# A change to a kernel

A Trainium2 kernel in raw Bass for eight cores. Each change is traced through the code before it is run; then its result is given, and at the end why.

## The inputs

From the reference program:

~~~python
D_MODEL = 1024
BATCH = 4
SEQ = 4096
DEPTH = 1
DEC_BATCH = 16
DEC_SEQ = 16
PAST_LEN = 4096
CHUNK = 64
D_MIX = D_MODEL
D_POOL = D_MIX // 2
D_CONV = D_MIX - D_POOL
POOL_WINDOWS = (2, 4, 8, 16)
N_POOL_GROUPS = len(POOL_WINDOWS)
POOL_GROUP = D_POOL // N_POOL_GROUPS
POOL_HIST = max(POOL_WINDOWS) - 1
CONV_WIDTH = 31
CONV_HIST = CONV_WIDTH - 1
D_IN = 2 * D_POOL + 3 * D_CONV
RMS_EPS = 1e-6
LN_EPS = 1e-5
kernel_name = "hymba_pool_conformer_stream"
def setup_inputs(seed: int = 0) -> dict:
    key = jax.random.key(seed)
    ks = jax.random.split(key, 16)
    f32 = jnp.float32
    nrm = lambda k, s: jax.random.normal(k, s, f32)
    return {
        'x_prompt': nrm(ks[0], (BATCH, SEQ, D_MODEL)),
        'x_sample': nrm(ks[1], (DEC_BATCH, DEC_SEQ, D_MODEL)),
        'cache_pool': nrm(ks[2], (DEPTH, DEC_BATCH, POOL_HIST, D_POOL)),
        'cache_conv': 0.5 * nrm(ks[3], (DEPTH, DEC_BATCH, CONV_HIST, D_CONV)),
        'norm_g': 1.0 + 0.05 * nrm(ks[4], (DEPTH, D_MODEL)),
        'w_in': nrm(ks[5], (DEPTH, D_MODEL, D_IN)) * D_MODEL ** -0.5,
        'pool_mix': nrm(ks[6], (DEPTH, N_POOL_GROUPS, POOL_GROUP, POOL_GROUP)) * POOL_GROUP ** -0.5,
        'pool_scale': 1.0 + 0.1 * nrm(ks[7], (DEPTH, D_POOL)),
        'dw_w': nrm(ks[8], (DEPTH, CONV_WIDTH, D_CONV)) * CONV_WIDTH ** -0.5,
        'dw_b': 0.02 * nrm(ks[9], (DEPTH, D_CONV)),
        'ln_g': 1.0 + 0.05 * nrm(ks[10], (DEPTH, D_CONV)),
        'ln_b': 0.02 * nrm(ks[11], (DEPTH, D_CONV)),
        'pw_w': nrm(ks[12], (DEPTH, D_CONV, D_CONV)) * D_CONV ** -0.5,
        'pw_b': 0.02 * nrm(ks[13], (DEPTH, D_CONV)),
        'w_out': nrm(ks[14], (DEPTH, D_MIX, D_MODEL)) * D_MIX ** -0.5,
        'final_g': 1.0 + 0.05 * nrm(ks[15], (D_MODEL,)),
    }
~~~

## The kernel

This version passes the check below. Parts that the changes do not touch are left out, as marked.

~~~python
import functools
from contextlib import ExitStack
import numpy as np
import concourse.bass as bass
import concourse.mybir as mybir
from concourse.bass_utils import run_bass_kernel_spmd
F32 = mybir.dt.float32
BF16 = mybir.dt.bfloat16
ALU = mybir.AluOpType
AF = mybir.ActivationFunctionType
class Sched:
    def __init__(self, nc):
        self.nc = nc
        self.ops = []
        self.last_w = {}
        self.readers = {}
        self.last_dma = {}
        self.cur_batch = {}
        self.batch_last = {}
        self.over = []
    def op(self, eng, fn, reads=(), writes=(), dma=None, batch=None):
        idx = len(self.ops)
        deps = set()
        for k in reads:
            if k in self.last_w:
                deps.add(self.last_w[k])
        for k in writes:
            if k in self.last_w:
                deps.add(self.last_w[k])
            deps.update(self.readers.get(k, ()))
            if k not in self.last_w:
                for new, olds in self.over:
                    if k.startswith(new):
                        for old in olds:
                            if old in self.last_w:
                                deps.add(self.last_w[old])
                            deps.update(self.readers.get(old, ()))
        same_batch = (batch is not None and self.cur_batch.get(dma) == batch)
        if dma is not None and dma in self.last_dma and not same_batch:
            deps.add(self.last_dma[dma])
        deps.discard(idx)
        self.ops.append(dict(eng=eng, fn=fn, deps=deps, dma=dma, batch=batch))
        if batch is not None:
            self.cur_batch[dma] = batch
            self.batch_last[(dma, batch)] = idx
        if dma is not None:
            self.last_dma[dma] = idx
        for k in writes:
            self.last_w[k] = idx
            self.readers[k] = set()
        for k in reads:
            self.readers.setdefault(k, set()).add(idx)
        return idx
    def emit(self, stack):
# ... lines 55 to 67 left out
        for i, o in enumerate(ops):
            need = {}
            for d in o['deps']:
                if ops[d]['batch'] is not None:
                    if o['batch'] == ops[d]['batch'] and o['dma'] == ops[d]['dma']:
                        continue
                    d = self.batch_last[(ops[d]['dma'], ops[d]['batch'])]
                sd = ops[d]['stream']
                if sd == 'pe' and o['eng'] == 'pe' and o['dma'] is None:
                    continue
                if sd not in need or pos[d] > pos[need[sd]]:
# ... lines 79 to 98 left out
        for st in cnt:
            nm = ('d_' + st[1]) if isinstance(st, tuple) else ('e_' + st)
            sems[st] = stack.enter_context(nc.semaphore(nm))
        nwait = 0
        for i, o in enumerate(ops):
            e = engs[o['eng']]
            ws = list(o['waits'])
            attach = ws.pop() if (ws and o['fn'] is not None) else None
            for d in ws:
                e.wait_ge(sems[ops[d]['stream']], val[d])
# ... lines 109 to 120 left out
NPH = 16
NQ = 4
TAU = 128
VT = 130
UT = 129
WINS = (2, 4, 8, 16)
NTAP = 31
NG = 64
GCH = 8
NCHUNK = 8
EPS_RMS = 1e-6
EPS_LN = 1e-5
NPP = 153
NHG = 4
NXA = 8
def build_program():
    nc = bass.Bass("TRN2", target_bir_lowering=False)
    def din(name, shape):
        return nc.dram_tensor(name, list(shape), F32, kind="ExternalInput").ap()
    def dout(name, shape):
        return nc.dram_tensor(name, list(shape), F32, kind="ExternalOutput").ap()
# ... lines 142 to 151 left out
    rows_d = din("rows", (1, 512))
    wt_d = din("wtab", (128, NCHUNK, 384))
    pp_d = din("pp", (128, NPP))
    id_d = din("ident", (128, 128))
# ... lines 156 to 158 left out
    vd_d = nc.dram_tensor("vdram", [NQ, 512, 4 * VT], BF16, kind="Internal").ap()
    base = (nc.sbuf_base + 63) // 64 * 64
    top = nc.sbuf_usable_end
    with ExitStack() as st:
        def at(off, name, shape, dt):
            n = 1
            for s_ in shape[1:]:
                n *= s_
            n *= 2 if dt == BF16 else 4
            off = (off + 31) // 32 * 32
            assert base + off + n <= top, (name, base + off + n, top)
            return nc.alloc_sbuf_tensor_at(name, list(shape), dt, offset=base + off), off + n
# ... lines 171 to 178 left out
        z_vs = o
        VS, o = at(o, "VS", (128, NG, VT), BF16)
        STG = {}
        for i, m in enumerate((8, 9, 10, 11)):
            STG[m], z = at(16384 + 4096 * i, "STG%d" % m, (128, 1024), F32)
        for i, m in enumerate((0, 4, 1, 5)):
            STG[m], z = at(z_win + 24576 + 4096 * i, "STG%d" % m, (128, 1024), F32)
        for i, m in enumerate((2, 6, 3, 7)):
            STG[m], z = at(z_vs + 4096 * i, "STG%d" % m, (128, 1024), F32)
        MIXC = [None, None]
        MIXC[0], z = at(z_vs, "MIXC0", (128, 4, 512), BF16)
        MIXC[1], z = at(z, "MIXC1", (128, 4, 512), BF16)
        assert z <= o
        z_u = o
        U, o = at(o, "U", (128, 4, NPH, UT), F32)
        CO, z = at(z_u, "CO", (128, NPH, 512), F32)
        assert z <= o
        z_a = o
        XA = []
        for k in range(4):
            t, o = at(o, "XA%d" % k, (128, 1024), F32)
            XA.append(t)
        HG = []
        for k in range(NHG):
            t, o = at(o, "HG%d" % k, (128, 1024), BF16)
            HG.append(t)
        THH, o = at(o, "THH", (128, 4, 64), F32)
        SGPH, o = at(o, "SGPH", (128, 4, 32), F32)
        PRODS, o = at(o, "PRODS", (128, 2, 16, NTAP), F32)
        PSA, o = at(o, "PSA", (128, 2, 32), F32)
        ONE, o = at(o, "ONE", (1, 128), F32)
        PSB, o = at(o, "PSB", (128, 2, 32), F32)
        PL, z = at(z_a, "PL", (128, 4, NPH, TAU), BF16)
        z_p = z
        PA, z = at(z, "PA", (128, NPH, UT), F32)
        PB, z = at(z, "PB", (128, NPH, UT), F32)
        o = max(o, z)
        SGC = [None, None]
        SGC[0], z = at(z_p, "SGC0", (128, 4, 512), F32)
        SGC[1], z = at(z, "SGC1", (128, 4, 512), F32)
        assert z <= o
        z_v = o
        VST = [None, None]
        VST[0], o = at(o, "VST0", (128, 4, 4, VT), BF16)
        VST[1], o = at(o, "VST1", (128, 4, 4, VT), BF16)
        TH = [None, None]
        TH[0], o = at(o, "TH0", (128, 512), F32)
        TH[1], o = at(o, "TH1", (128, 512), F32)
        SGP = [None] * 4
        SGP[2], z = at(z_v, "SGP2", (128, 512), F32)
        SGP[3], z = at(z, "SGP3", (128, 512), F32)
        SGP[0], z = at(o - 4096, "SGP0", (128, 512), F32)
        SGP[1], z = at(z, "SGP1", (128, 512), F32)
        assert z <= o
        LNOT, z = at(z_v, "LNOT", (128, 4, 512), BF16)
        LNZH, z = at(z, "LNZH", (32, 512), F32)
        ST, z = at(z, "ST", (128, 540), F32)
        assert z <= o - 4096
        assert z <= o
        z_w = o
        WT = [None] * 4
        for k in range(3):
            WT[k], o = at(o, "WT%d" % k, (128, 24, 128), BF16)
        z = z_w
        for k in range(4, NXA):
            t, z = at(z, "XA%d" % k, (128, 1024), F32)
            XA.append(t)
        XR = [None] * 4
        z = z_w
        for k in range(4):
            XR[k], z = at(z, "XR%d" % k, (128, 1024), F32)
        assert z <= o
        GB, z = at(o, "GB", (128, 1024), F32)
        WT[3], o = at(o, "WT3", (128, 24, 128), BF16)
        WTAB = [None, None]
        WTAB[0], o = at(o, "WTAB0", (128, 24, 16), F32)
        WTAB[1], o = at(o, "WTAB1", (128, 24, 16), F32)
        FGB, z = at(z_win + 24576, "FGB", (128, 1024), F32)
        ID32, o = at(o, "ID32", (128, 128), F32)
        IDB, o = at(o, "IDB", (128, 128), BF16)
        PP, o = at(o, "PP", (128, NPP), F32)
        o = (o + 31) // 32 * 32
        NEGH, o = at(o, "NEGH", (128, 4), F32)
        STAT, o = at(o, "STAT", (128, 72), F32)
        BNS, o = at(o, "BNS", (128, 17, 6), F32)
        MV, o = at(o, "MV", (128, 17, 2), F32)
        RLN, o = at(o, "RLN", (128, 17), F32)
        NMR, o = at(o, "NMR", (128, 17), F32)
        o = (o + 31) // 32 * 32
        IOT, o = at(o, "IOT", (128, 16), F32)
        CNT, o = at(o, "CNT", (128, 16), F32)
        INV, o = at(o, "INV", (128, 4, 16), F32)
        T16, o = at(o, "T16", (128, 16), F32)
        V32T, o = at(o, "V32T", (128, 4, 32), F32)
        VH, o = at(o, "VH", (128, 4, 16, 2), BF16)
        XH, o = at(o, "XH", (64, 1024), F32)
        HTH, o = at(o, "HTH", (128, 8, 64), BF16)
        US, o = at(o, "US", (128, 4, 2, 32), F32)
        VS32, o = at(o, "VS32", (128, 4, 2, 48), F32)
        PLS, o = at(o, "PLS", (128, 4, 32), BF16)
        PMW, o = at(o, "PMW", (128, 4, 128), BF16)
        z = 2048
        SGCH, o = at(o, "SGCH", (128, 4, 32), F32)
        COS, o = at(o, "COS", (128, 4, 32), F32)
        MIXPH, o = at(o, "MIXPH", (128, 4, 32), BF16)
        MIXCH, z = at(z, "MIXCH", (128, 4, 32), BF16)
        LNOTH, z = at(z, "LNOTH", (128, 4, 32), BF16)
        o_end = o
        PSB_ = [st.enter_context(nc.psum_tensor("PS%d" % s, [128, 512], F32)) for s in range(8)]
        PSH = [p.bitcast(BF16)[:] for p in PSB_]
        S = Sched(nc)
        k_win = ['WIN%d' % m for m in range(12)]
        k_u = ['U%dq%d' % (c, q) for c in range(4) for q in range(4)] + ['U%dh' % c for c in range(4)]
        k_a = ['XA%d' % k for k in range(NXA)] + ['HG%d' % k for k in range(NHG)] + ['PSA', 'PSB', 'PRS', 'ONE'] + \
            ['THH%d' % c for c in range(4)] + ['SGPH%d' % c for c in range(4)]
        k_v = ['VST%dc%d' % (s, c) for s in range(2) for c in range(4)] + ['VST0h', 'VST1h', 'TH0', 'TH1']
        k_w = ['WT%d_%d' % (s, j) for s in range(4) for j in range(8)]
        k_v0 = ['VST0c%d' % c for c in range(4)] + ['VST0h']
        k_v1 = ['VST1c%d' % c for c in range(4)] + ['VST1h']
        k_h0 = ['HT%d' % p for p in range(4)]
        for p in range(8, 16):
            S.over.append(('HT%d' % p, ['STG%d' % m for m in (8, 9, 10, 11)]))
        for m in (12, 16):
            S.over.append(('WIN%d' % m, ['STG%d' % i for i in (0, 4, 1, 5)]))
        for q in range(4):
            S.over.append(('VS%d' % q, ['STG%d' % i for i in (2, 6, 3, 7)]))
        for new, olds in (
                ('WOUT', k_win), ('PWW', k_win), ('DWB', k_win),
                ('MIXC', ['VS%d' % q for q in range(4)]), ('CO', k_u),
                ('PL', k_a), ('PA', k_a), ('PB', k_a), ('SGC', ['PA', 'PB']),
                ('SGP0', ['TH0']), ('SGP1', ['TH1']), ('SGP2', k_v0), ('SGP3', k_v0),
                ('LNOT', k_v0 + ['SGP2', 'SGP3']), ('LNZH', k_v0 + k_v1), ('XR', k_w),
                ('WT0_', ['XA%d' % k for k in range(4, NXA)]), ('WT1_', ['XA%d' % k for k in range(4, NXA)]),
                ('WT2_', ['XA%d' % k for k in range(4, NXA)]), ('WT3_', ['GB']), ('STO', k_v1),
                ('FGB', ['WIN12']),
                ('JUNKB', k_h0),
                ('MIXCH', k_h0), ('THLNO', k_h0), ('T16', [])):
            S.over.append((new, olds))
        held = set()
        cnt = dict(ps=0, hg=0, th=0, sgp=0, lt=0)
        def psum():
            while cnt['ps'] % 8 in held:
                cnt['ps'] += 1
            i = cnt['ps'] % 8
            cnt['ps'] += 1
            return i, 'PS%d' % i
        def r3(ap, a):
            return ap.rearrange("p (a b) -> p a b", a=a)
        def load(dst, src, key, chan, eng='sp', extra=()):
            S.op(eng, lambda e: e.dma_start(out=dst, in_=src), writes=[key] + list(extra), dma=chan)
        def act(out, in_, func, reads, writes, **kw):
            S.op('act', lambda e: e.activation(out=out, in_=in_, func=func, **kw), reads=reads, writes=writes)
        def tt(out, a, b, op, reads, writes, eng='dve'):
            S.op(eng, lambda e: e.tensor_tensor(out=out, in0=a, in1=b, op=op), reads=reads, writes=writes)
        def ts(out, a, s1, op0, reads, writes, s2=None, op1=None, eng='dve'):
            if op1 is None:
                S.op(eng, lambda e: e.tensor_scalar(out=out, in0=a, scalar1=s1, scalar2=None, op0=op0),
                     reads=reads, writes=writes)
            else:
                S.op(eng, lambda e: e.tensor_scalar(out=out, in0=a, scalar1=s1, scalar2=s2, op0=op0, op1=op1),
                     reads=reads, writes=writes)
        def stt(out, a, s, b, op0, op1, reads, writes):
            S.op('dve', lambda e: e.scalar_tensor_tensor(out=out, in0=a, scalar=s, in1=b, op0=op0, op1=op1),
                 reads=reads, writes=writes)
        def mm(out, lhsT, rhs, start, stop, reads, writes):
            S.op('pe', lambda e: e.matmul(out, lhsT=lhsT, rhs=rhs, start=start, stop=stop),
                 reads=reads, writes=writes)
        def tr(out, in_, ident, reads, writes):
            S.op('pe', lambda e: e.transpose(out=out, in_=in_, identity=ident), reads=reads, writes=writes)
        MU, MVB, MVA, MGP, MGC = 8, 0, 4, 12, 16
        wkey = {}
        def load_win(lo, hi, chan):
            for m in range(lo, hi):
                wkey[m] = 'WIN%d' % lo
            S.op('pool', lambda e: e.dma_start(out=WIN[:, lo:hi, :],
                                               in_=win_d[:, lo:hi].rearrange("p m k c -> p m (k c)")),
                 writes=['WIN%d' % lo], dma=chan)
        def stage_win(m, eng):
            load(STG[m][:], win_d[:, m].rearrange("p k c -> p (k c)"), 'STG%d' % m, 'w%d' % m, eng)
        def cast_win(m, eng):
            wkey[m] = 'WIN%d' % m
            S.op(eng, lambda e: e.tensor_copy(out=WIN[:, m, :], in_=STG[m][:]), reads=['STG%d' % m],
                 writes=['WIN%d' % m])
        def wk(m, k):
            return WIN[:, m, k * 128:(k + 1) * 128]
        xt_d = xp_d.rearrange("(t p) d -> p t d", p=NPH)
        def load_x(p, eng='sp'):
            s = p % NXA
            load(XA[s][:], xt_d[p], 'XA%d' % s, 'xa%d' % s, eng)
        def gain():
            S.op('dve', lambda e: e.memset(ONE[:], 1.0), writes=['ONE'])
            for hf in range(2):
                b, bk = psum()
                mm(PSB_[b][:], ONE[:], XH[0:1, hf * 512:(hf + 1) * 512], True, True, ['ONE', 'GROW'], [bk])
                S.op('dve', lambda e, b=b, hf=hf: e.tensor_copy(out=GB[:, hf * 512:(hf + 1) * 512], in_=PSB_[b][:]),
                     reads=[bk], writes=['GB'])
        hg_of = {}
        def stat(i, kind):
            c = i * 4 + kind
            return STAT[:, c:c + 1], 'ST%d' % c
        def rms(i, xt, xk, a, npart, junk, junkk):
            ss, ssk = stat(i, a)
            rs, rsk = stat(i, a + 1)
            S.op('act', lambda e: e.activation(out=junk, in_=xt, func=AF.Square, scale=1.0 / 32.0,
                                               accum_out=ss[0:npart, :]),
                 reads=[xk, 'STAT'], writes=[ssk, junkk])
            ts(ss[0:npart, :], ss[0:npart, :], EPS_RMS, ALU.add, [ssk], [ssk])
            tt(rs[0:npart, :], ss[0:npart, :], NEGH[0:npart, 0:1], ALU.pow, [ssk, 'NEGH', 'STAT'], [rsk], eng='pool')
            return rs, rsk
        def pre(p):
            n = 64 if p == 'h' else 128
            i = 16 if p == 'h' else p
            xt = XH[0:64, :] if p == 'h' else XA[p % NXA][:]
            xk = 'XH' if p == 'h' else 'XA%d' % (p % NXA)
            h = cnt['hg'] % NHG
            cnt['hg'] += 1
            rs, rsk = rms(i, xt, xk, 0, n, HG[h][0:n, :], 'HG%d' % h)
            hg_of[p] = h
            stt(HG[h][0:n, :], xt, rs[0:n, :], GB[0:n, :], ALU.mult, ALU.mult, [xk, rsk, 'GB'], ['HG%d' % h])
        def trans(p):
            n = 64 if p == 'h' else 128
            h = hg_of[p]
            b, bk = psum()
            for k in range(8):
                tr(PSH[b][:, k * n:(k + 1) * n], HG[h][0:n, k * 128:(k + 1) * 128], IDB[0:n, 0:n],
                   ['HG%d' % h, 'IDB'], [bk])
            if p == 'h':
                act(HTH[:], r3(PSH[b][:, 0:512], 8), AF.Copy, [bk], ['HTH'])
            else:
                q, pq = p // 4, p % 4
                act(HT[:, q, :, pq * 128:(pq + 1) * 128], r3(PSH[b], 8), AF.Copy, [bk], ['HT%d' % p])
        def proj(q, m):
            b, bk = psum()
            if q == 'h':
                n = 64 if m < 12 else 32
                for k in range(8):
                    mm(PSB_[b][:, 0:n], wk(m, k), HTH[:, k, 0:n], k == 0, k == 7, [wkey[m], 'HTH'], [bk])
            else:
                hk = ['HT%d' % (4 * q + j) for j in range(4)]
                for k in range(8):
                    mm(PSB_[b][:], wk(m, k), HT[:, q, k, :], k == 0, k == 7, [wkey[m]] + hk, [bk])
            return PSB_[b], bk
        def u_unit(q, c):
            acc, bk = proj(q, MU + c)
            if q == 'h':
                act(US[:, c, :, 16:32], r3(acc[:, 0:32], 2), AF.Copy, [bk], ['USn%d' % c])
                act(U[:, c, :, 0:1], acc[:, 32:64].rearrange("p (a b) -> p a b", b=2)[:, :, 1:2], AF.Copy,
                    [bk], ['U%dh' % c])
            else:
                act(U[:, c, 4 * q:4 * q + 4, 1:UT], r3(acc[:], 4), AF.Copy, [bk], ['U%dq%d' % (c, q)])
        def u_tiles(q):
            bs = [psum() for _ in range(4)]
            held.update(b for b, _ in bs)
            def tile(j, cs=(0, 1, 2, 3)):
                for c in cs:
                    for k in range(8):
                        mm(PSB_[bs[c][0]][:, j * 128:(j + 1) * 128], wk(MU + c, k),
                           HT[:, q, k, j * 128:(j + 1) * 128], k == 0, k == 7, [wkey[MU + c], 'HT%d' % (4 * q + j)],
                           [bs[c][1]])
            def out():
                for c in range(4):
                    act(U[:, c, 4 * q:4 * q + 4, 1:UT], r3(PSB_[bs[c][0]][:], 4), AF.Copy, [bs[c][1]],
                        ['U%dq%d' % (c, q)])
                    held.discard(bs[c][0])
            return tile, out
        def v_unit(q, c):
            acc, bk = proj(q, MVB + c)
            if q == 'h':
                act(THH[:, c, :], acc[:, 0:64], AF.Tanh, [bk], ['THH%d' % c], scale=0.5)
                acc2, bk2 = proj(q, MVA + c)
                stt(VS32[:, c, :, 32:48], r3(THH[:, c, 0:32], 2), 1.0, r3(acc2[:, 0:32], 2), ALU.add, ALU.mult,
                    [bk2, 'THH%d' % c], ['VSn%d' % c])
                stt(VH[:, c, :, :], THH[:, c, 32:64].rearrange("p (a b) -> p a b", b=2), 1.0,
                    acc2[:, 32:64].rearrange("p (a b) -> p a b", b=2), ALU.add, ALU.mult,
                    [bk2, 'THH%d' % c], ['VH%d' % c])
                return
            t = cnt['th'] % 2
            cnt['th'] += 1
            act(TH[t][:], acc[:], AF.Tanh, [bk], ['TH%d' % t], scale=0.5)
            acc2, bk2 = proj(q, MVA + c)
            s = q % 2
            th3, ac3 = r3(TH[t][:], 4), r3(acc2[:], 4)
            stt(VST[s][:, c, :, 2:VT], th3, 1.0, ac3, ALU.add, ALU.mult, [bk2, 'TH%d' % t], ['VST%dc%d' % (s, c)])
            v32 = V32T[:, c, :].rearrange("p (t a) -> p a t", t=2)[:, 4 * q:4 * q + 4, :]
            stt(v32, th3[:, :, 126:128], 1.0, ac3[:, :, 126:128], ALU.add, ALU.mult,
                [bk2, 'TH%d' % t], ['V32T%d_%d' % (q, c)])
        def v_halo(q):
            s = q % 2
            S.op('pool', lambda e: e.tensor_copy(out=VST[s][:, :, :, 0:2], in_=VH[:, :, 4 * q:4 * q + 4, :]),
                 reads=['VH%d' % c for c in range(4)], writes=['VST%dh' % s])
        def v_shuffle(q):
            s = q % 2
            S.op('sp', lambda e: e.dma_start(
                out=vd_d[q].rearrange("(c p) x -> p c x", p=128), in_=VST[s][:].rearrange("p c a x -> p c (a x)")),
                reads=['VST%dc%d' % (s, c) for c in range(4)] + ['VST%dh' % s], writes=['VD%d' % q], dma='vw%d' % s)
            S.op('sp', lambda e: e.dma_start(
                out=VS[32 * q:32 * q + 32, :, :],
                in_=vd_d[q].rearrange("(g j) (a x) -> (j a) g x", j=8, a=4)),
                reads=['VD%d' % q], writes=['VS%d' % q], dma='vr%d' % s)
        def add(out, a, b, rd, wr):
            tt(out, a, b, ALU.add, rd, wr)
        def pool_init():
            for t, k in ((PA, 'PA'), (PB, 'PB')):
                S.op('dve', lambda e, t=t: e.memset(t[:, :, 0:1], 0.0), writes=[k])
        def pool_group(c):
            uk = ['U%dq%d' % (c, q) for q in range(4)] + ['U%dh' % c]
            u3 = U[:, c]
            bufs = [(PA[:], 'PA'), (PB[:], 'PB')]
            items = []
            src, sk = u3, uk
            k = 1
            def level(dst, dk, src, sk, k):
                add(dst[:, k:16, :], src[:, k:16, :], src[:, 0:16 - k, :], sk, [dk])
                add(dst[:, 0:k, 1:UT], src[:, 0:k, 1:UT], src[:, 16 - k:16, 0:TAU], sk, [dk])
            def last(src, sk):
                stt(PL[:, c, :, :], src[:, :, 1:UT], 1.0 / WINS[c], u3[:, :, 1:UT], ALU.mult, ALU.subtract,
                    sk + uk, ['PL%d' % c])
                tt(T16[:], src[:, :, 1:2].rearrange("p a b -> p (a b)"), INV[:, c, :], ALU.mult,
                   sk + ['INV%d' % c], ['T16'])
                tt(PL[:, c, :, 0:1].rearrange("p a b -> p (a b)"), T16[:],
                   u3[:, :, 1:2].rearrange("p a b -> p (a b)"), ALU.subtract, ['T16'] + uk, ['PL%d' % c])
            n = 0
            while k < WINS[c]:
                dst, dk = bufs[n % 2]
                n += 1
                items.append(functools.partial(level, dst, dk, src, sk, k))
                src, sk = dst, [dk]
                k *= 2
            items.append(functools.partial(last, src, sk))
            return items
        def pool_sample():
            for m, w in enumerate(WINS):
                uk = ['USn%d' % m, 'USh%d' % m]
                us = US[:, m]
                src, sk = us, uk
                bufs = [(PSA, 'PSA'), (PSB, 'PSB')]
                k = 1
                n = 0
                lo = 16 - (w - 1)
                while k < w:
                    dst, dk = bufs[n % 2]
                    n += 1
                    lo += k
                    add(dst[:, :, lo:32], src[:, :, lo:32], src[:, :, lo - k:32 - k], sk, [dk])
                    src, sk = dst, [dk]
                    k *= 2
                assert lo == 16
                stt(r3(PLS[:, m, :], 2), src[:, :, 16:32], 1.0 / w, us[:, :, 16:32], ALU.mult, ALU.subtract,
                    sk + uk, ['PLS%d' % m])
        def gp_unit(q, c):
            acc, bk = proj(q, MGP + c)
            b, pk = psum()
            if q == 'h':
                act(SGPH[:, c, :], acc[:, 0:32], AF.Silu, [bk], ['SGPH%d' % c])
                mm(PSB_[b][:, 0:32], PMW[:, c, :], PLS[:, c, :], True, True, ['PMW', 'PLS%d' % c], [pk])
                stt(MIXPH[:, c, :], PSB_[b][:, 0:32], PP[:, c:c + 1], SGPH[:, c, :], ALU.mult, ALU.mult,
                    [pk, 'PP', 'SGPH%d' % c], ['MIXPH%d' % c])
                return
            s = cnt['sgp'] % 4
            cnt['sgp'] += 1
            act(SGP[s][:], acc[:], AF.Silu, [bk], ['SGP%d' % s])
            plq = PL[:, c, 4 * q:4 * q + 4, :].rearrange("p a b -> p (a b)")
            mm(PSB_[b][:], PMW[:, c, :], plq, True, True, ['PMW', 'PL%d' % c], [pk])
            stt(plq, PSB_[b][:], PP[:, c:c + 1], SGP[s][:], ALU.mult, ALU.mult,
                [pk, 'PP', 'SGP%d' % s], ['MIXP%d_%d' % (q, c)])
        def load_wt(ch):
            load(WTAB[ch % 2][:].rearrange("p a b -> p (a b)"), wt_d[:, ch, :], 'WTAB%d' % (ch % 2),
                 'wtab%d' % (ch % 2))
        def build_wt(ch, js=range(8)):
            s = ch % 4
            for j in js:
                act(WT[s][:, :, j * 16:(j + 1) * 16], WTAB[ch % 2][:], AF.Copy, ['PP', 'WTAB%d' % (ch % 2)],
                    ['WT%d_%d' % (s, j)], scale=PP[:, 13 + j:14 + j])
            if 7 in js and ch + 2 < NCHUNK:
                load_wt(ch + 2)
        vsk = ['VS%d' % q for q in range(4)]
        def conv_chunk(ch):
            s = ch % 4
            for hf in range(2):
                b, bk = psum()
                for gl in range(4):
                    g = ch * 8 + hf * 4 + gl
                    for bb in range(3):
                        mm(PSB_[b][:, gl * 128:(gl + 1) * 128], VS[:, g, 2 - bb:2 - bb + 128],
                           WT[s][:, (hf * 4 + gl) * 3 + bb, :], bb == 0, bb == 2,
                           vsk + ['WT%d_%d' % (s, j) for j in range(8)], [bk])
                c0 = (ch * 8 + hf * 4) * 8
                tt(CO[:, :, c0:c0 + 32], PSB_[b][:].rearrange("p (c t) -> p t c", t=16),
                   DWB[:, c0:c0 + 32].unsqueeze(1).to_broadcast([128, 16, 32]),
                   ALU.add, [bk, 'DWB'], ['CO%d_%d' % (ch, hf)])
        cok = ['CO%d_%d' % (ch, hf) for ch in range(8) for hf in range(2)]
        def conv_sample(cs):
            for c in cs:
                dw = PP[:, 21 + 31 * c:21 + 31 * c + 31]
                for s in range(2):
                    row = VS32[:, c, s, 2:33]
                    win = bass.AP(row.tensor, row.offset, [list(row.ap[0]), [1, 16], [1, NTAP]])
                    tt(PRODS[:, s], win, dw.unsqueeze(1).to_broadcast([128, 16, NTAP]), ALU.mult,
                       ['VSn%d' % c, 'VSh%d' % c, 'PP'], ['PRS'])
                S.op('dve', lambda e, c=c: e.tensor_reduce(
                    out=COS[:, c, :], in_=PRODS[:].rearrange("p s t k -> p (s t) k"),
                    axis=mybir.AxisListType.X, op=ALU.add),
                    reads=['PRS'], writes=['CS%d' % c])
                ts(COS[:, c, :], COS[:, c, :], 0.5, ALU.mult, ['CS%d' % c, 'PP'], ['CS%d' % c],
                   s2=PP[:, 4 + c:5 + c], op1=ALU.add)
        def ln_stats(q):
            for p in range(4 * q, 4 * q + 4):
                S.op('dve', lambda e, p=p: e.bn_stats(out=BNS[:, p, :], in_=CO[:, p, :]),
                     reads=cok, writes=['BNS%d' % p])
            for p in range(4 * q, 4 * q + 4):
                S.op('dve', lambda e, p=p: e.bn_aggr(out=MV[:, p, :], in_=BNS[:, p, :]),
                     reads=['BNS%d' % p], writes=['MV%d' % q])
            ln_rs(4 * q, 4, 128, 'MV%d' % q, 'RLN%d' % q, 'NMR%d' % q)
        def ln_rs(i, w, n, mk, rk, nk):
            rs, nm = RLN[0:n, i:i + w], NMR[0:n, i:i + w]
            ts(rs, MV[0:n, i:i + w, 1:2].rearrange("p a b -> p (a b)"), EPS_LN, ALU.add, [mk], [rk])
            tt(rs, rs, NEGH[0:n, 0:w], ALU.pow, [rk, 'NEGH'], [rk], eng='pool')
            stt(nm, MV[0:n, i:i + w, 0:1].rearrange("p a b -> p (a b)"), -1.0, rs, ALU.mult, ALU.mult, [mk, rk], [nk])
        def ln_apply_p(q, pq):
            p = 4 * q + pq
            act(CO[:, p, :], CO[:, p, :], AF.Identity, cok + ['RLN%d' % q, 'NMR%d' % q], ['CZ%d' % p],
                scale=RLN[:, p:p + 1], bias=NMR[:, p:p + 1])
        def ln_apply(q):
            for pq in range(4):
                ln_apply_p(q, pq)
        def lno_trans(q):
            for c in range(4):
                b, bk = psum()
                for pq in range(4):
                    tr(PSB_[b][:, pq * 128:(pq + 1) * 128], CO[:, 4 * q + pq, c * 128:(c + 1) * 128], ID32[:],
                       ['CZ%d' % (4 * q + pq), 'ID32'], [bk])
                act(LNOT[:, c, :], PSB_[b][:], AF.Silu, [bk, 'PP'], ['LNOT%d' % c],
                    scale=PP[:, 145 + c:146 + c], bias=PP[:, 149 + c:150 + c])
        def ln_h():
            b, bk = psum()
            for c in range(4):
                tr(PSB_[b][0:32, c * 128:(c + 1) * 128], COS[:, c, :], ID32[:], ['CS%d' % c, 'ID32'], [bk])
            S.op('dve', lambda e: e.bn_stats(out=BNS[0:32, 16, :], in_=PSB_[b][0:32, :]), reads=[bk], writes=['BNS16'])
            S.op('dve', lambda e: e.bn_aggr(out=MV[0:32, 16, :], in_=BNS[0:32, 16, :]), reads=['BNS16'],
                 writes=['MVh'])
            ln_rs(16, 1, 32, 'MVh', 'RLNh', 'NMRh')
            act(LNZH[:], PSB_[b][0:32, :], AF.Identity, [bk, 'RLNh', 'NMRh'], ['LNZH'],
                scale=RLN[0:32, 16:17], bias=NMR[0:32, 16:17])
        def lno_trans_h():
            b, bk = psum()
            for c in range(4):
                tr(PSB_[b][:, c * 32:(c + 1) * 32], LNZH[:, c * 128:(c + 1) * 128], ID32[0:32, 0:32],
                   ['LNZH', 'ID32'], [bk])
            for c in range(4):
                act(LNOTH[:, c, :], PSB_[b][:, c * 32:(c + 1) * 32], AF.Silu, [bk, 'PP'], ['THLNO'],
                    scale=PP[:, 145 + c:146 + c], bias=PP[:, 149 + c:150 + c])
        def pw(q):
            s = q if q == 'h' else q % 2
            n = 32 if q == 'h' else 512
            src = LNOTH if q == 'h' else LNOT
            for m in range(4):
                b, bk = psum()
                for c in range(4):
                    mm(PSB_[b][:, 0:n], PWW[:, c, m * 128:(m + 1) * 128], src[:, c, 0:n], c == 0, c == 3,
                       ['PWW', 'THLNO' if q == 'h' else 'LNOT%d' % c], [bk])
                dst = MIXCH[:, m, :] if q == 'h' else MIXC[s][:, m, :]
                sg = SGCH[:, m, :] if q == 'h' else SGC[s][:, m, :]
                stt(dst, PSB_[b][:, 0:n], PP[:, 8 + m:9 + m], sg, ALU.add, ALU.mult,
                    [bk, 'PP', ('SGCH_%d' % m if q == 'h' else 'SGC%s_%d' % (s, m))], [('MIXCH_%d' % m if q == 'h' else 'MIXC%s_%d' % (s, m))] )
        def gc_unit(q, m):
            acc, bk = proj(q, MGC + m)
            if q == 'h':
                act(SGCH[:, m, :], acc[:, 0:32], AF.Silu, [bk], ['SGCH_%d' % m])
            else:
                act(SGC[q % 2][:, m, :], acc[:], AF.Silu, [bk], ['SGC%d_%d' % (q % 2, m)])
        def load_xr(p):
            s = p % 4
            load(XR[s][:], xt_d[p], 'XR%d' % s, 'xr%d' % s, 'sp')
        def out_mm(p, nh):
            b, bk = psum()
            n = 32 if p == 'h' else 128
            for e_ in range(8):
# ... lines 656 to 664 left out
                mm(PSB_[b][0:n, :], lh, WOUT[:, e_, nh * 512:(nh + 1) * 512], e_ == 0, e_ == 7, [lk, 'WOUT'], [bk])
            xr, xk = (XH[0:32, :], 'XH') if p == 'h' else (XR[p % 4][:], 'XR%d' % (p % 4))
            tt(xr[:, nh * 512:(nh + 1) * 512], PSB_[b][0:n, :], xr[:, nh * 512:(nh + 1) * 512], ALU.add,
               [bk, xk], [xk])
        def fin(p):
            n = 32 if p == 'h' else 128
            i = 16 if p == 'h' else p
            xr, xk = (XH[0:32, :], 'XH') if p == 'h' else (XR[p % 4][:], 'XR%d' % (p % 4))
            return rms(i, xr, xk, 2, n, JUNKB[0:n, :], 'JUNKB')
        def fin2(p, rs, rsk):
            n = 32 if p == 'h' else 128
            xr, xk = (XH[0:32, :], 'XH') if p == 'h' else (XR[p % 4][:], 'XR%d' % (p % 4))
            stt(xr, xr, rs[0:n, :], FGB[0:n, :], ALU.mult, ALU.mult, [xk, rsk, 'FGB'], [xk])
            if p == 'h':
                S.op('sp', lambda e: e.dma_start(out=ys_d, in_=xr), reads=[xk], writes=['o_ys'], dma='st_s')
            else:
                S.op('sp', lambda e: e.dma_start(
                    out=yp_d.rearrange("(t p) d -> p t d", p=NPH)[p], in_=xr),
                    reads=[xk], writes=['o_yp%d' % p], dma='st%d' % (p % 4))
        def cache_in():
            load(US[:].rearrange("p c s t -> p (c s t)"), cpool_d, 'USh0', 'c_sta', 'sp',
                 ['USh%d' % c for c in range(1, 4)] + ['USn%d' % c for c in range(4)])
            load(VS32[:].rearrange("p c s t -> p (c s t)"), cconv_d, 'VSh0', 'c_stb', 'sp',
                 ['VSh%d' % c for c in range(1, 4)] + ['VSn%d' % c for c in range(4)])
            vh = ['VSh%d' % c for c in range(4)]
            ts(VS32[:], VS32[:], 2.0, ALU.mult, vh, vh + ['VSn%d' % c for c in range(4)], eng='pool')
        def state_out():
            def put(a, shape, src, scale, reads, key):
                n = 1
                for s_ in shape:
                    n *= s_
                dst = ST[:, a:a + n]
                dst = dst.rearrange("p (c t) -> p c t", c=4) if len(shape) == 2 else \
                    dst.rearrange("p (c s t) -> p c s t", c=4, s=2)
                if scale is None:
                    S.op('pool', lambda e: e.tensor_copy(out=dst, in_=src), reads=reads, writes=[key])
                else:
                    ts(dst, src, scale, ALU.mult, reads, [key], eng='pool')
            put(60, (4, 2, 15), US[:, :, :, 17:32], None, ['USn%d' % c for c in range(4)], 'STO1')
            put(300, (4, 2, 30), VS32[:, :, :, 18:48], 0.5,
                ['VSn%d' % c for c in range(4)] + ['VSh%d' % c for c in range(4)], 'STO3')
            put(0, (4, 15), U[:, :, 1:16, TAU:UT].rearrange("p c a b -> p c (a b)"), None,
                ['U%dq%d' % (c, q) for c in range(4) for q in range(4)], 'STO0')
            put(180, (4, 30), V32T[:, :, 2:32], 0.5, ['V32T%d_%d' % (q, c) for c in range(4) for q in range(4)], 'STO2')
            S.op('sp', lambda e: e.dma_start(out=st_d, in_=ST[:]), reads=['STO%d' % i for i in range(4)],
                 writes=['o_st'], dma='st_a')
        JUNKB = at(0, "JUNKB", (128, 1024), BF16)[0]
        S.op('pool', lambda e: e.memset(NEGH[:], -0.5), writes=['NEGH'])
        S.op('pool', lambda e: e.memset(STAT[:], 0.0), writes=['STAT'])
        S.op('pool', lambda e: e.iota(IOT[:], [[1, 16]], base=0, channel_multiplier=0,
                                      allow_small_or_imprecise_dtypes=True), writes=['IOT'])
        load(XH[0:1, :], ng_d, 'GROW', 'c_gb')
        load_x(0)
        load(ID32[:], id_d, 'ID32', 'c_id', 'act')
        stage_win(8, 'sp')
        stage_win(9, 'sp')
        load_x(1)
        stage_win(10, 'sp')
        stage_win(11, 'sp')
        load_x(2)
        load_x(3)
        for m in (0, 4, 1, 5, 2, 6):
            stage_win(m, 'sp')
        load_x(4)
        load_x(5)
        stage_win(3, 'sp')
        stage_win(7, 'sp')
        load_x(6)
        load_x(7)
        S.op('dve', lambda e: e.tensor_copy(out=IDB[:], in_=ID32[:]), reads=['ID32'], writes=['IDB'])
        gain()
        utile, uout = u_tiles(0)
        pre(0)
        cast_win(8, 'dve')
        cast_win(9, 'dve')
        trans(0)
        pre(1)
        utile(0, (0, 1))
        cast_win(10, 'dve')
        cast_win(11, 'dve')
        trans(1)
        pre(2)
        utile(0, (2, 3))
        trans(2)
        pre(3)
        utile(1)
        trans(3)
        utile(2)
        utile(3)
        uout()
        load_x(8)
        load_x(9)
        load(XH[:], xh_d, 'XH', 'c_xh', 'sp', ['GROW'])
        load_x(10)
        load_x(11)
        S.op('sp', lambda e: e.dma_start(out=PP[:], in_=pp_d), writes=['PP'], dma='c_pp')
        for m in (0, 4, 1, 5, 2, 6):
            cast_win(m, 'pool')
        v_unit(0, 0)
        v_unit(0, 1)
        pre(4)
        v_unit(0, 2)
        pre(5)
        cast_win(3, 'pool')
        cast_win(7, 'pool')
        utile, uout = u_tiles(1)
        trans(4)
        utile(0)
        trans(5)
        utile(1)
        pre(6)
        v_unit(0, 3)
        pre(7)
        trans(6)
        utile(2)
        trans(7)
        utile(3)
        uout()
        cache_in()
        for p in range(12, 16):
            load_x(p)
        pre(8)
        v_unit(1, 0)
        pre(9)
        v_unit(1, 1)
        pre('h')
        trans(8)
        pre(10)
        v_unit(1, 2)
        trans(9)
        trans('h')
        pre(11)
        v_unit('h', 0)
        v_unit('h', 1)
        v_unit(1, 3)
        v_unit('h', 2)
        v_unit('h', 3)
        v_halo(0)
        v_shuffle(0)
        v_halo(1)
        v_shuffle(1)
        S.op('pool', lambda e: e.dma_start(out=PMW[:], in_=pmw_d), writes=['PMW'], dma='wpm')
        load_win(12, 16, 'wgp')
        load_win(16, 20, 'wgc')
        trans(10)
        pre(12)
        trans(11)
        pre(13)
        u_unit(2, 0)
        u_unit(2, 1)
        trans(12)
        pre(14)
        u_unit(2, 2)
        trans(13)
        pre(15)
        u_unit(2, 3)
        for c in range(4):
            u_unit('h', c)
        load_wt(0)
        load_wt(1)
        trans(14)
        trans(15)
        pool_sample()
        ts(CNT[:], IOT[:], PP[:, 12:13], ALU.add, ['IOT', 'PP'], ['CNT'], s2=1.0, op1=ALU.add)
        for m, w in enumerate(WINS):
            ts(INV[:, m, :], CNT[:], float(w), ALU.min, ['CNT'], ['INV%d' % m])
            S.op('dve', lambda e, m=m: e.reciprocal(out=INV[:, m, :], in_=INV[:, m, :]),
                 reads=['INV%d' % m], writes=['INV%d' % m])
        conv_sample((0, 1))
        for c in (3, 2, 1, 0):
            u_unit(3, c)
            if c < 2:
                for i in (c, c + 2):
                    gp_unit('h', i)
                    gc_unit('h', i)
        conv_sample((2, 3))
        pool_init()
        pg = iter([x for c in (3, 2, 1, 0) for x in pool_group(c)])
        def pooling(n):
            for _ in range(n):
                f = next(pg, None)
                if f is not None:
                    f()
        pooling(1)
        v_halo(2)
        for c in range(4):
            v_unit(2, c)
            build_wt(c // 2, range(4 * (c % 2), 4 * (c % 2) + 4))
            pooling(1)
        v_shuffle(2)
        v_halo(3)
        for c in range(4):
            v_unit(3, c)
            build_wt(2 + c // 2, range(4 * (c % 2), 4 * (c % 2) + 4))
            pooling(1)
        v_shuffle(3)
        state_out()
        load(DWB[:], rows_d[0:1, :].partition_broadcast(128), 'DWB', 'c_sta')
        for q in range(4):
            gp_unit(q, 3)
            pooling(1)
        for q in range(4):
            gp_unit(q, 2)
            pooling(1)
        pooling(20)
        S.op('pool', lambda e: e.dma_start(out=PWW[:], in_=pww_d), reads=['VS3'], writes=['PWW'], dma='wpm')
        S.op('pool', lambda e: e.dma_start(out=WOUT[:], in_=wout_d), reads=['VS3'], writes=['WOUT'], dma='wgp')
        ch = 0
        for c in (1, 0):
            for q in range(4):
                conv_chunk(ch)
                gp_unit(q, c)
                if ch + 4 < NCHUNK:
                    build_wt(ch + 4)
                ch += 1
        load(FGB[:], fg_d.partition_broadcast(128), 'FGB', 'c_stb')
        for p in range(4):
            load_xr(p)
        ln_stats(0)
        for m in range(4):
            gc_unit(0, m)
        ln_apply(0)
        ln_h()
        ln_stats(1)
        for m in range(3):
            gc_unit(1, m)
        lno_trans(0)
        gc_unit(1, 3)
        pw(0)
        ln_apply_p(1, 0)
# ... lines 895 to 897 left out
        def fin_pend():
            fin2(*pend)
            if pend[0] != 'h' and pend[0] + 4 < NPH:
                load_xr(pend[0] + 4)
        for q in range(4):
            for pq in range(4):
# ... lines 904 to 909 left out
                if q < 2:
                    gc_unit(q + 2, pq)
                if p == 1:
                    lno_trans_h()
                if p == 2:
                    pw('h')
                if pq == 1 and q < 3:
                    lno_trans(q + 1)
                if pq == 2 and q < 3:
                    pw(q + 1)
                if q < 3 and pq == 0:
                    ln_apply_p(q + 1, 3)
                if q < 2 and pq == 1:
                    ln_stats(q + 2)
                if q < 2 and pq >= 2:
                    ln_apply_p(q + 2, pq - 2)
                if q < 2 and pq == 3:
                    ln_apply_p(q + 2, 2)
            if q == 1:
# ... lines 929 to 940 left out
_CACHE = {}
def _get_program():
    if 'nc' not in _CACHE:
        _CACHE['nc'], _CACHE['info'] = build_program()
    return _CACHE['nc']
def _pack_pp(inp, pos0):
    pp = np.zeros((128, NPP), np.float32)
    def col4(v):
        return np.ascontiguousarray(np.asarray(v, np.float32).reshape(4, 128).T)
# ... lines 950 to 957 left out
    pp[:, 149:153] = col4(inp['ln_b'][0])
    pp[:, 21:145] = dw.T.reshape(4, 128, NTAP).transpose(1, 0, 2).reshape(128, 4 * NTAP)
    return pp
def _wtab(dw):
    w = np.zeros((512, 96), np.float32)
    w[:, 32:32 + NTAP] = np.asarray(dw, np.float32).T
    r = np.arange(128)
    s = 4 * (r // 32) + r % 4
# ... lines 966 to 969 left out
    k = 30 + s[:, None, None] - p[None, None, :] - 16 * b[None, :, None]
    ch = 8 * g[None, :] + j[:, None]
    t = w[ch[:, :, None, None], 32 + k[:, None, :, :]]
    return np.ascontiguousarray(t.reshape(128, NCHUNK, 384))
def _channels(cache, width, at):
    out = np.zeros((128, 4, 2, width), np.float32)
    n = cache.shape[1]
    out[:, :, :, at:at + n] = cache.transpose(2, 0, 1).reshape(4, 128, 2, n).transpose(1, 0, 2, 3)
    return out.reshape(128, 8 * width)
def _rows(a, *dims):
    return a.reshape((128, 4) + dims).transpose(2, 3, 1, 0).reshape(dims + (512,))
# ... lines 981 to 998 left out
        wtab=_wtab(inp['dw_w'][0]),
# ... lines 1000 to 1010 left out
        m.update(xp=xp, xh=xh,
                 cpool=_channels(cpool[2 * c:2 * c + 2], 32, 1),
                 cconv=_channels(cconv[2 * c:2 * c + 2], 48, 2),
                 pp=_pack_pp(inp, float(s * 2048)))
# ... lines 1015 to 1035 left out
~~~

## The check

Each version is built for the chip and then run in the instruction-level simulator with its race detector on. The run must end, and the outputs must be finite and agree with the reference within bounds. A version can fail by a data race, a semaphore race, a deadlock, NaN or inf, wrong values, a read of memory that it has not written, or a refusal by the build. The simulator fills memory that was never written with NaN and refuses most reads of bytes that still belong to an earlier tile.

## Change 1, to the kernel above

~~~diff
--- before.py
+++ after.py
@@ -203,8 +203,6 @@
             t, o = at(o, "HG%d" % k, (128, 1024), BF16)
             HG.append(t)
         THH, o = at(o, "THH", (128, 4, 64), F32)
-        SGPH, o = at(o, "SGPH", (128, 4, 32), F32)
-        PRODS, o = at(o, "PRODS", (128, 2, 16, NTAP), F32)
         PSA, o = at(o, "PSA", (128, 2, 32), F32)
         ONE, o = at(o, "ONE", (1, 128), F32)
         PSB, o = at(o, "PSB", (128, 2, 32), F32)
@@ -232,7 +230,7 @@
         assert z <= o
         LNOT, z = at(z_v, "LNOT", (128, 4, 512), BF16)
         LNZH, z = at(z, "LNZH", (32, 512), F32)
-        ST, z = at(z, "ST", (128, 540), F32)
+        ST, z = at(max(z, z_v + 6144), "ST", (128, 540), F32)
         assert z <= o - 4096
         assert z <= o
         z_w = o
@@ -249,10 +247,13 @@
             XR[k], z = at(z, "XR%d" % k, (128, 1024), F32)
         assert z <= o
         GB, z = at(o, "GB", (128, 1024), F32)
+        z = o
         WT[3], o = at(o, "WT3", (128, 24, 128), BF16)
-        WTAB = [None, None]
-        WTAB[0], o = at(o, "WTAB0", (128, 24, 16), F32)
-        WTAB[1], o = at(o, "WTAB1", (128, 24, 16), F32)
+        PRODS, z = at(z, "PRODS", (128, 2, 16, NTAP), F32)
+        WTAB = [None] * 4
+        for k in range(3):
+            WTAB[k], o = at(o, "WTAB%d" % k, (128, 24, 16), F32)
+        WTAB[3], z = at(z_v + 4160, "WTAB3", (128, 24, 16), F32)
         FGB, z = at(z_win + 24576, "FGB", (128, 1024), F32)
         ID32, o = at(o, "ID32", (128, 128), F32)
         IDB, o = at(o, "IDB", (128, 128), BF16)
@@ -280,6 +281,7 @@
         z = 2048
         SGCH, o = at(o, "SGCH", (128, 4, 32), F32)
         COS, o = at(o, "COS", (128, 4, 32), F32)
+        SGPH, o = at(o, "SGPH", (128, 4, 32), F32)
         MIXPH, o = at(o, "MIXPH", (128, 4, 32), BF16)
         MIXCH, z = at(z, "MIXCH", (128, 4, 32), BF16)
         LNOTH, z = at(z, "LNOTH", (128, 4, 32), BF16)
@@ -289,8 +291,8 @@
         S = Sched(nc)
         k_win = ['WIN%d' % m for m in range(12)]
         k_u = ['U%dq%d' % (c, q) for c in range(4) for q in range(4)] + ['U%dh' % c for c in range(4)]
-        k_a = ['XA%d' % k for k in range(NXA)] + ['HG%d' % k for k in range(NHG)] + ['PSA', 'PSB', 'PRS', 'ONE'] + \
-            ['THH%d' % c for c in range(4)] + ['SGPH%d' % c for c in range(4)]
+        k_a = ['XA%d' % k for k in range(NXA)] + ['HG%d' % k for k in range(NHG)] + ['PSA', 'PSB', 'ONE'] + \
+            ['THH%d' % c for c in range(4)]
         k_v = ['VST%dc%d' % (s, c) for s in range(2) for c in range(4)] + ['VST0h', 'VST1h', 'TH0', 'TH1']
         k_w = ['WT%d_%d' % (s, j) for s in range(4) for j in range(8)]
         k_v0 = ['VST0c%d' % c for c in range(4)] + ['VST0h']
@@ -307,9 +309,9 @@
                 ('MIXC', ['VS%d' % q for q in range(4)]), ('CO', k_u),
                 ('PL', k_a), ('PA', k_a), ('PB', k_a), ('SGC', ['PA', 'PB']),
                 ('SGP0', ['TH0']), ('SGP1', ['TH1']), ('SGP2', k_v0), ('SGP3', k_v0),
-                ('LNOT', k_v0 + ['SGP2', 'SGP3']), ('LNZH', k_v0 + k_v1), ('XR', k_w),
+                ('LNOT', k_v0 + ['SGP2', 'SGP3']), ('WTAB3', k_v1), ('LNZH', k_v0 + k_v1 + ['WTAB3']), ('XR', k_w),
                 ('WT0_', ['XA%d' % k for k in range(4, NXA)]), ('WT1_', ['XA%d' % k for k in range(4, NXA)]),
-                ('WT2_', ['XA%d' % k for k in range(4, NXA)]), ('WT3_', ['GB']), ('STO', k_v1),
+                ('WT2_', ['XA%d' % k for k in range(4, NXA)]), ('WT3_', ['GB', 'PRS']), ('PRS', ['GB']), ('STO', k_v1),
                 ('FGB', ['WIN12']),
                 ('JUNKB', k_h0),
                 ('MIXCH', k_h0), ('THLNO', k_h0), ('T16', [])):
@@ -541,16 +543,15 @@
             mm(PSB_[b][:], PMW[:, c, :], plq, True, True, ['PMW', 'PL%d' % c], [pk])
             stt(plq, PSB_[b][:], PP[:, c:c + 1], SGP[s][:], ALU.mult, ALU.mult,
                 [pk, 'PP', 'SGP%d' % s], ['MIXP%d_%d' % (q, c)])
+        wslot = (0, 1, 2, 0, 1, 2, 3, 0)
         def load_wt(ch):
-            load(WTAB[ch % 2][:].rearrange("p a b -> p (a b)"), wt_d[:, ch, :], 'WTAB%d' % (ch % 2),
-                 'wtab%d' % (ch % 2))
+            i = wslot[ch]
+            load(WTAB[i][:].rearrange("p a b -> p (a b)"), wt_d[:, ch, :], 'WTAB%d' % i, 'wtab%d' % i)
         def build_wt(ch, js=range(8)):
-            s = ch % 4
+            s, i = ch % 4, wslot[ch]
             for j in js:
-                act(WT[s][:, :, j * 16:(j + 1) * 16], WTAB[ch % 2][:], AF.Copy, ['PP', 'WTAB%d' % (ch % 2)],
+                act(WT[s][:, :, j * 16:(j + 1) * 16], WTAB[i][:], AF.Copy, ['PP', 'WTAB%d' % i],
                     ['WT%d_%d' % (s, j)], scale=PP[:, 13 + j:14 + j])
-            if 7 in js and ch + 2 < NCHUNK:
-                load_wt(ch + 2)
         vsk = ['VS%d' % q for q in range(4)]
         def conv_chunk(ch):
             s = ch % 4
@@ -767,77 +768,73 @@
         pre(5)
         cast_win(3, 'pool')
         cast_win(7, 'pool')
+        trans(4)
+        trans(5)
+        v_unit(0, 3)
+        pre(6)
+        pre(7)
+        for p in range(12, 14):
+            load_x(p)
         utile, uout = u_tiles(1)
-        trans(4)
+        trans(6)
         utile(0)
-        trans(5)
         utile(1)
-        pre(6)
-        v_unit(0, 3)
-        pre(7)
-        trans(6)
+        pre(8)
+        trans(7)
+        pre(9)
+        for p in range(14, 16):
+            load_x(p)
+        cache_in()
         utile(2)
-        trans(7)
         utile(3)
         uout()
-        cache_in()
-        for p in range(12, 16):
-            load_x(p)
-        pre(8)
+        trans(8)
+        pre('h')
         v_unit(1, 0)
-        pre(9)
+        trans(9)
+        pre(10)
+        pre(11)
         v_unit(1, 1)
-        pre('h')
-        trans(8)
-        pre(10)
-        v_unit(1, 2)
-        trans(9)
         trans('h')
-        pre(11)
+        trans(10)
+        pre(12)
+        pre(13)
         v_unit('h', 0)
         v_unit('h', 1)
-        v_unit(1, 3)
-        v_unit('h', 2)
-        v_unit('h', 3)
-        v_halo(0)
-        v_shuffle(0)
-        v_halo(1)
-        v_shuffle(1)
+        trans(11)
         S.op('pool', lambda e: e.dma_start(out=PMW[:], in_=pmw_d), writes=['PMW'], dma='wpm')
         load_win(12, 16, 'wgp')
         load_win(16, 20, 'wgc')
-        trans(10)
-        pre(12)
-        trans(11)
-        pre(13)
-        u_unit(2, 0)
-        u_unit(2, 1)
-        trans(12)
         pre(14)
-        u_unit(2, 2)
-        trans(13)
-        pre(15)
-        u_unit(2, 3)
+        v_unit('h', 2)
+        v_unit('h', 3)
         for c in range(4):
             u_unit('h', c)
+        v_halo(0)
+        v_shuffle(0)
+        u_unit(2, 0)
+        trans(12)
+        u_unit(2, 1)
+        pre(15)
+        trans(13)
+        u_unit(2, 2)
         load_wt(0)
         load_wt(1)
+        load_wt(2)
         trans(14)
+        u_unit(2, 3)
         trans(15)
+        v_unit(1, 2)
         pool_sample()
         ts(CNT[:], IOT[:], PP[:, 12:13], ALU.add, ['IOT', 'PP'], ['CNT'], s2=1.0, op1=ALU.add)
         for m, w in enumerate(WINS):
             ts(INV[:, m, :], CNT[:], float(w), ALU.min, ['CNT'], ['INV%d' % m])
             S.op('dve', lambda e, m=m: e.reciprocal(out=INV[:, m, :], in_=INV[:, m, :]),
                  reads=['INV%d' % m], writes=['INV%d' % m])
-        conv_sample((0, 1))
-        for c in (3, 2, 1, 0):
-            u_unit(3, c)
-            if c < 2:
-                for i in (c, c + 2):
-                    gp_unit('h', i)
-                    gc_unit('h', i)
-        conv_sample((2, 3))
+        conv_sample((0,))
+        u_unit(3, 3)
+        u_unit(3, 2)
+        conv_sample((1,))
         pool_init()
         pg = iter([x for c in (3, 2, 1, 0) for x in pool_group(c)])
         def pooling(n):
@@ -846,11 +843,24 @@
                 if f is not None:
                     f()
         pooling(1)
+        v_unit(1, 3)
+        v_halo(1)
+        v_shuffle(1)
+        pooling(1)
+        u_unit(3, 1)
+        u_unit(3, 0)
+        pooling(1)
         v_halo(2)
         for c in range(4):
             v_unit(2, c)
+            gp_unit('h', c)
+            gc_unit('h', c)
             build_wt(c // 2, range(4 * (c % 2), 4 * (c % 2) + 4))
-            pooling(1)
+            if c % 2:
+                load_wt(3 + c // 2)
+                conv_sample((2 + c // 2,))
+            else:
+                pooling(1)
         v_shuffle(2)
         v_halo(3)
         for c in range(4):
@@ -858,6 +868,9 @@
             build_wt(2 + c // 2, range(4 * (c % 2), 4 * (c % 2) + 4))
             pooling(1)
         v_shuffle(3)
+        load_wt(5)
+        load_wt(7)
+        load_wt(6)
         state_out()
         load(DWB[:], rows_d[0:1, :].partition_broadcast(128), 'DWB', 'c_sta')
         for q in range(4):
~~~

### Trace

1. The hunks, in order.
 - SGPH and PRODS leave the z_a block.
 - ST is placed at `max(z, z_v + 6144)`.
 - PRODS goes where GB and WT3 lie. WTAB grows to four slots, slot 3 at `z_v + 4160`.
 - SGPH goes after COS.
 - `k_a` loses PRS and SGPH.
 - Overlay entries change for WTAB3, LNZH, WT3_ and PRS.
 - `load_wt`/`build_wt` use `wslot`, and the automatic reload is gone.
 - Middle schedule: trans, pre, load_x, v_unit, u_unit, cache_in, halo and shuffle calls are reordered.
 - conv_sample, gp/gc 'h', pooling and explicit load_wt calls are moved; load_wt(5), (7), (6) come before `state_out()`.

2. The z_a block. XA0-3 take 0..16384, HG to 24576, THH to 25600, PSA to 25856, ONE to 26368, PSB to 26624. The overlay takes PL 0..16384, PA to 24640, PB to 32896. Before, the tail ended at 31104, so `o = max(o, z)` gives 32896 both times. SGC ends at 32768, so its assertion holds.

3. The z_v block. VST0 0..4160, VST1 ..8320, TH0 ..10368, TH1 ..12416. LNOT ..4096, LNZH 4096..6144, ST 6144..8304, below o - 4096 = 8320. WTAB3 is 24*16*4 = 1536 bytes, 4160..5696: it meets VST1 and LNZH, and misses SGP2/3, LNOT, ST and TH.

4. Total space. Growth is WTAB2 (1536) plus SGPH (512) = 2048 bytes. The first allocations are left out; offsets such as STG at 16384 and FGB at z_win + 24576, with the index shapes, suggest HT 32768 and WIN 40960.
 - With VS 16640 and U 33024: 123392. z_a gives 156288, z_v 168704, WT0-2 187136, WT3 193280, three WTAB 197888.
 - ID32 and IDB 198656; PP ends 199268; STAT ends 199616; BNS 200024; MV 200168; RLN 200260; NMR 200356; IOT to T16 200832.
 - V32T 201344, VH 201600, XH 205696, HTH 206720, US 207744, VS32 209280, PLS 209536, PMW 210560.
 - SGCH 211072, COS 211584, SGPH 212096, MIXPH 212352.
 The Trainium skill's SBUF page gives about 208 KiB usable, 212992. That leaves 640 bytes for the rounded base. The base value is not printed; a small one fits, so this remains a modest risk.

5. How overlays are guarded. `op` applies `over` only when `k not in self.last_w`, so every use of the old tenant must be recorded before the new key's first write. Each moved tenant is tested on that.

6. PA, PB and PL against k_a. `pool_init()` is now followed by v_unit(1,3), v_unit(2,...) and gp/gc 'h'. Does any of them still touch a k_a buffer? SGPH and PRODS would, but both are outside z_a now. THH is touched only by v_unit('h',...), all four before. PSA/PSB are used by pool_sample, before. The last XA and HG uses are pre(15) and trans(15), before. v_halo reads VH, a separate buffer.

7. PRODS on GB and WT3. The first 'PRS' write is in `conv_sample((0,))`. GB's last reader is pre(15), issued earlier, and `('PRS', ['GB'])` orders it. conv_sample(1), (2), (3) run, the last at c = 3 of the v_unit(2) loop. WT3 is first written by build_wt(3,...) at c = 2 of the next loop. `('WT3_', ['GB', 'PRS'])` adds the last writer and the tensor_reduce that reads PRS, for each of the eight WT3_j keys. PRODS is 3968 bytes, inside GB's 4096 and WT3's 6144.

8. The table slots by hand, `wslot = (0, 1, 2, 0, 1, 2, 3, 0)`.
 - load 0, 1, 2 fill slots 0, 1, 2.
 - Loop q=2: c=0,1 build ch 0 from slot 0, then load_wt(3) refills slot 0; c=2,3 build ch 1, then load_wt(4) refills slot 1.
 - Loop q=3: c=0,1 build ch 2 from slot 2; c=2,3 build ch 3 from slot 0.
 - Then load_wt(5) to slot 2, load_wt(7) to slot 0, load_wt(6) to slot 3.
 - Conv loop: ch 4 reads slot 1, ch 5 slot 2, ch 6 slot 3, ch 7 slot 0, each holding its own table. Eight loads replace the removed automatic ones. The key 'WTAB%d' % i carries both RAW and WAR.

9. WTAB3. Could load_wt(6) land while v_shuffle(3) still reads VST1? Its first write takes `('WTAB3', k_v1)`, whose readers include the 'vw1' DMA, so it waits on that DMA's completion. Afterwards LNZH is written in ln_h and its entry lists WTAB3, whose readers are the eight activations of build_wt(6), issued in the conv loop. ST does not share bytes with WTAB3.

10. HG slots, four of them. pre 4,5,6,7 take 0,1,2,3; 8 takes 0 after trans(4); 9 takes 1 after trans(5); 'h' takes 2 after trans(6); 10 takes 3 after trans(7). 11 takes 0 after trans(8); 12 takes 1 after trans(9); 13 takes 2 after trans('h'); 14 takes 3 after trans(10); 15 takes 0 after trans(11). trans(12)..(15) then read 1, 2, 3, 0. No row is overwritten before its transpose.

11. XA slots. load_x(12), (13) use slots 4, 5 after pre(4), pre(5); load_x(14), (15) use 6, 7 after pre(6), pre(7). All are loaded before their pre. WT0-2, lying on XA4-7, are first written after pre(15) and name XA4-7.

12. Banks. u_tiles(1) holds four; until `uout()` only trans(6) and trans(7) allocate, and `psum` skips held ones. utile(0..3) read HT4..HT7, transposed before each. Each column group completes k = 0..7 before the next start, so the bank-wide bit clearing that the Trainium skill's PSUM page describes harms no open sum.

13. Values at moved reads. u_unit(2,0) follows trans(8..11); u_unit(3,...) follows trans(15). v_unit(0,3) follows casts 3 and 7. cache_in precedes the 'h' units that overwrite USn and VSn. All v_unit('h') precede v_halo(0). u_unit('h') precedes pool_sample, which precedes gp_unit('h'). PMW, WIN12 and WIN16 are loaded before.

14. VST reuse. v_shuffle(0) precedes v_halo(2) and v_unit(2); v_unit(1,2), v_unit(1,3), v_halo(1), v_shuffle(1) all precede v_halo(3) and v_unit(3). Staging casts of STG2,6,3,7 precede VS writes.

15. Pooling. 14 items: 5 + 4 + 3 + 2. One, one, one, then two in loop q=2 make 5, finishing group 3; its U3q3 and halo exist. Four in loop q=3 finish group 2, which reads U2 from u_unit(3,2). gp_unit(q,3) and gp_unit(q,2) find their PL complete.

16. Prefix side effects. 'SGCH_0' begins with 'SGC', so it waits on PA and PB as recorded so far. Those are earlier operations, so the added wait cannot form a cycle. No printed call passes `batch`, so dependencies all point backward in program order. `emit` is partly left out and is not judged.

17. Weighing. The riskiest new access is the load into WTAB3 over VST1, closed by `('WTAB3', k_v1)`, with LNZH closed by its added 'WTAB3'. PRODS is closed by the PRS and WT3_ entries. No operand changes engine or memory kind. The remaining doubt is the roughly 640-byte space margin, since the base is unprinted. The forecast is that the version passes.

Verdict before the run: it passes the check (chance of passing: 88 in 100).

### Result

The version passed the check. It also gave the right result on a Trainium2 chip.

## Why change 1 passed

A near version failed with a data race:

~~~text
RaceCondition: Single-core race (core 0)
WRITE(SGPH_74) without proper synchronization with prior op READ(PB_80) which is DVE instruction #96, but this WRITE is only synchronized with DVE instructions through #64.
Prior Instruction I-1152 : DVE TensorTensor wait:S[e_dve]>=70 out=[dt.float32@PA_79_set+516:[[2064, 128], [1, 1548]]] in=[dt.float32@PB_80_set+516:[[2064, 128], [1, 1548]], dt.float32@PB_80_set:[[2064, 128], [1, 1548]]] op=AluOpType.add  update:S[e_dve]++1
Current Instruction I-1188 : ACT Activation wait:S[e_pe]>=66 out=[dt.float32@SGPH_74_set:[[128, 128], [1, 32]]] in=[dt.float32@PS1_set:[[512, 128], [1, 32]], 0, 1, 0] func=ActivationFunctionType.Silu  update:S[e_act]++1
~~~

From that version to this one:

~~~diff
--- before.py
+++ after.py
@@ -204,5 +204,4 @@
             HG.append(t)
         THH, o = at(o, "THH", (128, 4, 64), F32)
-        SGPH, o = at(o, "SGPH", (128, 4, 32), F32)
         PSA, o = at(o, "PSA", (128, 2, 32), F32)
         ONE, o = at(o, "ONE", (1, 128), F32)
@@ -283,4 +282,5 @@
         SGCH, o = at(o, "SGCH", (128, 4, 32), F32)
         COS, o = at(o, "COS", (128, 4, 32), F32)
+        SGPH, o = at(o, "SGPH", (128, 4, 32), F32)
         MIXPH, o = at(o, "MIXPH", (128, 4, 32), BF16)
         MIXCH, z = at(z, "MIXCH", (128, 4, 32), BF16)
@@ -293,5 +293,5 @@
         k_u = ['U%dq%d' % (c, q) for c in range(4) for q in range(4)] + ['U%dh' % c for c in range(4)]
         k_a = ['XA%d' % k for k in range(NXA)] + ['HG%d' % k for k in range(NHG)] + ['PSA', 'PSB', 'ONE'] + \
-            ['THH%d' % c for c in range(4)] + ['SGPH%d' % c for c in range(4)]
+            ['THH%d' % c for c in range(4)]
         k_v = ['VST%dc%d' % (s, c) for s in range(2) for c in range(4)] + ['VST0h', 'VST1h', 'TH0', 'TH1']
         k_w = ['WT%d_%d' % (s, j) for s in range(4) for j in range(8)]
@@ -832,6 +832,8 @@
             S.op('dve', lambda e, m=m: e.reciprocal(out=INV[:, m, :], in_=INV[:, m, :]),
                  reads=['INV%d' % m], writes=['INV%d' % m])
+        conv_sample((0,))
         u_unit(3, 3)
         u_unit(3, 2)
+        conv_sample((1,))
         pool_init()
         pg = iter([x for c in (3, 2, 1, 0) for x in pool_group(c)])
@@ -857,10 +859,11 @@
             if c % 2:
                 load_wt(3 + c // 2)
-            pooling(1)
+                conv_sample((2 + c // 2,))
+            else:
+                pooling(1)
         v_shuffle(2)
         v_halo(3)
         for c in range(4):
             v_unit(3, c)
-            conv_sample((c,))
             build_wt(2 + c // 2, range(4 * (c % 2), 4 * (c % 2) + 4))
             pooling(1)
~~~

PB covers bytes 24640 to 32896 of the block at `z_a`. In the near version SGPH followed THH there, at 25600 to 26112, inside PB. The rule comes from the code: `op` consults `over` only when `k not in self.last_w`, so an entry orders a new tenant after old uses already recorded, never an old tenant's later write after the new one.

`pool_init()` had made the first PB write before `gp_unit('h', c)` ran in the v_unit(2) loop. Listing SGPH in `k_a` therefore gave no edge from PB's readers to the later Silu write. The message names that pair: I-1152, a DVE add of twelve planes (1548 = 12*129) into PA with PB as input, which is the k = 4 level, and I-1188, the activation writing SGPH. The activation is synchronized with DVE only through #64, while the read is #96.

This version allocates SGPH after COS, in memory no other tensor shares, so the moved 'h' units may run amid pooling. The `k_a` deletion drops a name no longer needed there. The starting kernel also kept SGPH inside PB, but all its `gp_unit('h', i)` calls preceded `pool_init()`, and `k_a` ordered PB's first write after them.

The trace in hindsight. The forecast was right. Step 6 decided it, asking what after `pool_init()` still touches the shared block and answering "SGPH and PRODS would, but both are outside z_a now"; the near run shows the SGPH half. Step 8 is false in "Eight loads replace the removed automatic ones": six automatic reloads went, for tables 2 to 7, while loads 0 and 1 were already explicit. Its slot walk stands. Step 4's sum, recounted, gives 212352 and 640 bytes left; it rested on guessed HT and WIN allocations and an unprinted base, and the build settles that it fits. Step 16 left `emit` unjudged; the clean run shows no fault from it on these inputs. Step 17 ranked WTAB3 riskiest; a race there was not run.

To carry over. When calls are moved past the first write of a buffer that overlays theirs, check that their tensors no longer share its bytes, because a one-time overlay entry taken at that first write does not order old-tenant writes recorded later.
